# A change to a kernel

A Trainium2 kernel in raw Bass. Each change is traced through the code before it is run; then its result is given, and at the end why.

## The inputs

From the reference program:

~~~python
D_MODEL = 1024
BATCH = 1
SEQ = 512
DEPTH = 2
CHUNK = 64
HGRN_BLOCK = 16
SB_BLOCK = 128
N_EVEN = (DEPTH + 1) // 2
N_ODD = DEPTH // 2
A_HEADS = 4
A_DK = 128
A_DV = 128
A_QK = A_HEADS * A_DK
A_V = A_HEADS * A_DV
B_HEADS = 4
B_HD = 128
B_WIDTH = B_HEADS * B_HD
P_EVEN = 2 * A_QK + 2 * A_V + 3 * B_WIDTH
MIX_EVEN = A_V + B_WIDTH
C_HEADS = 8
C_DQK = 64
C_DV = 128
C_QK = C_HEADS * C_DQK
C_V = C_HEADS * C_DV
C_CONV = 4
P_ODD = 2 * C_QK + 2 * C_V + 2 * C_HEADS
FFN_DIM = 2816
FFN_CONV = 3
EPS = 1e-6
DEPTH_2 = 1
HEAD_DIM = 64
N_HEADS = D_MODEL // HEAD_DIM
N_HEADS_A = N_HEADS // 2
N_HEADS_B = N_HEADS - N_HEADS_A
DILATED_CONFIGS = ((128, 1), (512, 4), (2048, 16))
BLOCK = 128
KV_RANK = D_MODEL // 8
IDX_HEADS = 8
IDX_DIM = 64
IDX_SCALE = (IDX_HEADS * IDX_DIM) ** -0.5
TOPK_MAX = 256
D_FF = -(-8 * D_MODEL // (3 * 256)) * 256
D_IN = sum(SPLITS)
_drawn_inputs = setup_inputs
def setup_inputs(seed=0):
    out = dict(first_inputs(seed))
    for name, value in second_inputs(seed + 1).items():
        if name != "x":
            out[name + "_2"] = value
    return out
def setup_inputs(seed=0):
    import zlib
    import numpy as np
    out = dict(_drawn_inputs(seed))
    spreads = {}
    factors = {'norm_mix_g': 4.187,
     'norm_ffn_g': 4.337,
     'hgrn_norm_g': 7.382,
     'odd_conv_b': 7.48,
     'odd_norm_g': 8.0,
     'ffn_conv_b': 5.152,
     'b_ada_2': 3.361,
     'g_attn_2': 3.771,
     'kv_norm_g_2': 8.0,
     'g_ffn_2': 8.0,
     'g_final_2': 2.791}
    for name, (base, spread) in spreads.items():
        noise = np.random.default_rng([zlib.crc32(name.encode()), seed]).standard_normal(out[name].shape)
        drawn = base * np.exp(spread * noise) if base else spread * noise
        out[name] = jnp.asarray(drawn.astype(out[name].dtype))
    for name, factor in factors.items():
        out[name] = (out[name] * factor).astype(out[name].dtype)
    return out
~~~

## The kernel

This version passes the check below. Parts that the changes do not touch are left out, as marked.

~~~python
from contextlib import ExitStack
import numpy as np
import concourse.bass as bass
from concourse import mybir
F32 = mybir.dt.float32
F32R = mybir.dt.float32r
U8 = mybir.dt.uint8
ALU = mybir.AluOpType
ACT = mybir.ActivationFunctionType
ds = bass.ds
P = 128
D = 1024
T = 512
KT = D // P
NTB = T // P
FF = 2816
FT = FF // P
EPS = 1e-6
CHUNK = 1024
RAW = 2
SPL = 4
TRI = sum(T - P * i for i in range(NTB))
NEG = -1e30
TAKEN = -3e38
TOPK = min(256, T // 4)
N_HEADS = 16
COLS = [("ada_b", 144), ("norm_mix_g", 16), ("norm_ffn_g", 16), ("hgrn_g", 4),
        ("oconv_w", 32), ("oconv_b", 8), ("onorm_g", 8), ("fconv_w", 132), ("fconv_b", 44),
        ("final_g", 8), ("g_attn", 8), ("kv_g", 1), ("g_ffn", 8), ("g_final", 8), ("eps", 1), ("gate_b", 2)]
COL = {}
NCOL = 0
for _name, _n in COLS:
    COL[_name] = NCOL
    NCOL += _n
PHASES = [("even_in", 28, (9, 9, 5, 5)), ("even_out", 8, (2, 2, 2, 2)), ("ffn0", 44, (11, 11, 11, 11)),
          ("down0", 24, (2, 2, 2, 2)), ("odd_in", 24, (4, 4, 4, 4)), ("odd_out", 8, (2, 2, 2, 2)),
          ("ffn1", 44, (11, 11, 11, 11)), ("down1", 24, (2, 2, 2, 2)), ("idx_in", 6, (2, 2, 1, 1)),
          ("attn_in", 16, (5, 5, 3, 3)), ("attn_out", 8, (2, 2, 2, 2)), ("ffn2", 44, (11, 11, 11, 11)),
          ("down2", 24, (2, 2, 2, 2))]
N0, G0 = {}, {}
NCHUNK = 0
_g = (1, 1, 1, 1)
for _name, _n, _u in PHASES:
    N0[_name], G0[_name] = NCHUNK, _g
    NCHUNK += _n
    _g = tuple(a + b for a, b in zip(_g, _u))
ADA_EARLY = 16
ADA_SLOTS = 4
WARM = (1, 2, 3, 10)
DOWN = (8, 8, 6)
# ... lines 51 to 56 stand in the diff
SLOPE_A, SLOPE_B = slopes()
PAIR_J = [[(1, 384), (2, 0), (1, 0), (0, 0)], [(4, 384), (2, 256), (4, 0), (3, 0)]]
HEAD_BANK = [[(0, 0), (1, 0), (2, 0), (1, 384)], [(4, 0), (3, 0), (2, 256), (3, 384)]]
HEAD_PAIRS = 4
# ... lines 61 to 66 stand in the diff
PAIR = 40
EARLY_HEADS = 5
EARLY_ROUNDS = 4
MID_ROUNDS = 8
WIDE_OUT = 3
ATTN_BANK = (0, 1, 2, 0, 3, 1, 2, 3)
SPREAD_BANK = (2, 1, 2, 1, 2, 3, 1, 2)
SPREAD_AFTER = {2: 1, 3: 2, 4: 3, 6: 4, 7: 5}
CONST = [("ident", 128), ("ones", 128), ("neg_incl", 128), ("neg_ones", 128), ("after", 128),
         ("neg", 128), ("zero", 128), ("dist", 512), ("logmult", 512), ("sel", 1024), ("selcol", 64)]
CST = {}
NCONST = 0
for _name, _n in CONST:
    CST[_name] = NCONST
    NCONST += _n
NMASK = 11
def constants():
    p = np.arange(128)[:, None]
    f = np.arange(128)[None, :]
    c = np.zeros((128, NCONST), np.float32)
    c[:, CST["ident"]:][:, :128] = (p == f)
    c[:, CST["ones"]:][:, :128] = 1.0
    c[:, CST["neg_incl"]:][:, :128] = -(p >= f).astype(np.float32)
    c[:, CST["neg_ones"]:][:, :128] = -1.0
    c[:, CST["after"]:][:, :128] = (f > p)
    c[:, CST["neg"]:][:, :128] = NEG
    u = np.arange(512)[None, :]
    dist = p + 384 - u
    c[:, CST["dist"]:][:, :512] = dist
    mult = (dist >= 0) * ((dist <= 128).astype(int) + (dist % 4 == 0) + (dist % 16 == 0))
    c[:, CST["logmult"]:][:, :512] = np.where(mult > 0, np.log(np.maximum(mult, 1)), NEG)
    for h in range(8):
        c[:, CST["selcol"] + 9 * h] = 1.0
        c[h, CST["sel"] + 128 * h:CST["sel"] + 128 * h + 128] = 1.0
        c[32 + h, CST["sel"] + 128 * h:CST["sel"] + 128 * h + 128] = 1.0
    m = np.zeros((128, NMASK, 128), np.float32)
    x = (p ^ f) * (f > p)
    for lv in range(7):
        m[:, lv] = x >= 2 ** lv
    m[:, 7] = p == f
    m[:, 8] = f > p
    m[:, 9] = p >= f
    m[:, 10] = p > f
    return c, m.reshape(128, NMASK * 128).astype(np.uint8)
class Link:
    def __init__(self, eng, sem):
        self.eng, self.sem, self.n = eng, sem, 0
    def __call__(self, ins):
        ins.then_inc(self.sem, 1)
        self.n = self.n + 1
        self.eng.wait_ge(self.sem, self.n)
    def inside(self, i, per):
        self.base = self.n
        self.n = self.base + i * per
    def left(self, count, per):
        self.n = self.base + count * per
def build(nc, x_in, wstream, adastream, c_in, ccol_in, cols_in, const_in, mask_in, gatew_in, wuk_in, wuv_in, out):
    with ExitStack() as ctx:
        def sem(name):
            return ctx.enter_context(nc.semaphore(name))
        def sb(name, shape, dt=F32, where=ctx):
# ... lines 128 to 148 left out
        G = [ctx.enter_context(nc.psum_tensor(f"gemm{i}", [P, T], F32)) for i in range(4)]
# ... lines 150 to 168 left out
        with ExitStack() as r:
# ... lines 170 to 178 left out
            E1 = [QKP[:, TRI * i:TRI * i + TRI] for i in range(3)]
            PP = [work[:].rearrange("p a t -> p (a t)")[:, 0:TRI], PT[:, 12:16, :].rearrange("p a t -> p (a t)")[:, 0:TRI]]
# ... lines 181 to 188 left out
            def stick_parts(h):
                return [(slice(512 * b, min(512 * b + 512, TRI)), SETS[h][b][:, 0:512 if b < 2 else 256]) for b in range(3)]
        with ExitStack() as r:
            sb("o_over_h", [P, 2 * KT * T], F32, r)
            NUM = ada_raw[:].rearrange("p s (a t) -> p (s a) t", t=T)
            OE = sb("o_e", [P, 2, TRI], F32, r)
            OW = sb("o_w", [P, 2, TRI], F32, r)
# ... lines 196 to 218 left out
        with ExitStack() as r:
# ... lines 220 to 222 left out
            SC = sb("b_score", [P, TRI], F32, r)
            DL = sb("b_dist", [P, 1024], F32, r)
            BI = sb("b_bias", [P, 4, TRI], F32, r)
            zmem = ada_raw[:].rearrange("p s n -> p (s n)")
            Z = [zmem[:, TRI * i:TRI * i + TRI] for i in range(3)] + [cact[:].rearrange("p m n -> p (m n)")[:, 0:TRI]]
            PS = sb("b_pt", [P, 2, TRI], F32, r)
# ... lines 229 to 234 left out
            wirow = PS[0:8, 0, 0:T]
# ... lines 236 to 278 left out
        S = {}
        def sig(name):
            if name not in S:
                S[name] = sem(name)
            return S[name]
# ... lines 284 to 371 left out
        def _(pe):
# ... lines 373 to 491 left out
            def norm(r):
# ... lines 493 to 501 left out
                elif r != 6:
# ... lines 503 to 611 left out
            def level(L):
# ... lines 613 to 624 left out
                for h in range(4):
# ... lines 626 to 632 left out
                    elif L == 8:
# ... lines 634 to 855 left out
            for u in range(4):
                tile_chunk(4 + N0["odd_out"] + u, (N0["odd_out"] + u) % SPL, u, 1 + G0["odd_out"][u])
            norm(3)
            tiles("ffn1", 11)
            down("down1", 1)
            norm(4)
            first_tiles("idx_in", FILL["idx_in"])
            bc[0] += 1
            bcast(M[1], bc[0])
            for c in range(2, 6):
                tile_chunk(N0["idx_in"] + c, (N0["idx_in"] + c) % SPL, c % 4, G0["idx_in"][c % 4] + c // 4)
            def index_logits(g):
                if g == 0:
                    pe.wait_ge(sig("x_normed"), KT)
                    pe.wait_ge(gfree[0], G0["attn_in"][0])
                    pe.wait_ge(gfree[3], G0["attn_in"][3])
                else:
                    pe.wait_ge(sig("ix_relu"), 2 * g)
                for a, j in SCORE_ORDER:
                    rows = slice(64 * a, 64 * a + 64)
                    b, o = PAIR_J[a][j]
                    if (a, j) == (1, 1):
                        pe.wait_ge(sig("pair_half"), HEAD_PAIRS + g + 1)
                    mm = pe.matmul(SB5[b][:, o:o + P * (j + 1)], T2[rows, g, j * P:(j + 1) * P], T2[rows, 4, 0:P * (j + 1)],
                                   start=True, stop=True)
                    if (a, j) == (0, 1):
                        mm.then_inc(sig("pair_half"), 1)
                    if j == 0:
                        mm.then_inc(sig(f"pair_mm{a}"), 1)
            def attn_tile(c):
                u = ATTN_BANK[c]
                tile_chunk(N0["attn_in"] + c, (N0["attn_in"] + c) % SPL, u, G0["attn_in"][u] + ATTN_BANK[:c].count(u))
            index_logits(0)
            for j in range(NTB):
                mm = pe.transpose(G[2][:, 8 * j:8 * j + 8], wirow[:, j * P:(j + 1) * P], const("ident")[0:8, 0:8])
            mm.then_inc(sig("wi_t"), 1)
            attn_tile(0)
            index_logits(1)
            attn_tile(1)
            index_logits(2)
            pe.wait_ge(sig("wi_ready"), 1)
            attn_tile(2)
            index_logits(3)
            attn_tile(3)
            pe.wait_ge(sig("ckv_sq"), 1)
            pe.wait_ge(sig("ix_relu"), 8)
            for j in range(NTB):
                mm = pe.matmul(normps[:, j:j + 1], sqt[:, 0, j * P:(j + 1) * P], const("ones")[:, 0:1], start=True, stop=True)
            mm.then_inc(norm_sum, 1)
            attn_tile(4)
            bc[0] += 1
            bcast(rstdps, bc[0])
            for c in range(5, 8):
                attn_tile(c)
            pe.wait_ge(sig("ckv_n"), 1)
            for u in range(4):
                pe.matmul(M[u][:], wuk[:, u, :], T2[:, 5, :], start=True, stop=True).then_inc(sig("kb_mm"), 1)
            for j in range(NTB):
# ... lines 914 to 920 stand in the diff
                    if p == 4:
# ... lines 922 to 928 stand in the diff
                        pe.wait_ge(sig("att_half"), p + 1)
                    if p == 0 and b == 4:
                        pe.wait_ge(gfree[3], G0["attn_out"][3])
                    mm = pe.matmul(SB5[b][:, o:o + P * (j + 1)], T2[rows, q0 + p % 4, j * P:(j + 1) * P],
# ... lines 933 to 946 stand in the diff
                    slot(p, c)
                    for a, i, o in PIECES[c]:
                        z = Z[(2 * p + a) % 4]
                        for j in range(i, NTB):
                            mm = pe.transpose(G[c % 2][:, o + P * (j - i):o + P * (j - i) + P],
                                              z[:, OFF_J[j] + i * P:OFF_J[j] + (i + 1) * P], const("ident"))
                    mm.then_inc(sig("att_t"), 1)
            def inverse_rows(p):
                pe.wait_ge(sig("att_r"), p + 1)
                slot(p, 5)
                for j in range(NTB):
                    for a in range(2):
                        q = 8 * (p % 2) + 4 * a + j
                        mm = pe.matmul(G[1][64 * a:64 * a + 64, j * P:(j + 1) * P], rsm[:, q:q + 1].broadcast_to([P, 64]), const("ident"),
                                       start=True, stop=True)
                        if j == NTB - 1:
                            mm.then_inc(sig("att_t") if a else sig("att_i0"), 1)
            def values(p):
                if p == 0:
# ... lines 966 to 972 stand in the diff
                        h = 2 * (p % 4) + a
                        mm = pe.matmul(G[2][64 * a:64 * a + 64, i * P:T], v[:, i, 64 * h:64 * h + 64],
# ... lines 975 to 994 stand in the diff
            down("down2", 2)
            norm(6)
        @block.vector
        def _(dve):
            link = Link(dve, dve_step)
            diags = [0]
            inverses_done = [0]
            def product_sum(w, c, start, total):
                dve.tensor_tensor_reduce(w, w, c, 1.0, start, ALU.mult, ALU.add, total).then_inc(ada_used, 1)
            def ada_chunks(q, turn, us, c):
                if us[0] == 0:
                    dve.wait_ge(mod_added, q - 3)
                for u in us:
                    dve.wait_ge(ada_loaded[u], 16 * turn + 16)
                    product_sum(ada_raw[:, u, :], c, 0.0, modsum[:, u:u + 1])
                if us[-1] == 3:
                    dve.wait_ge(ada_used, 4 * q + 4)
                    dve.tensor_tensor(modv[:, ds(4 * q, 4)], modsum[:], cols[:, ds(4 * q + COL["ada_b"], 4)], ALU.add).then_inc(mod_added, 1)
            C1, C2 = cact[:, 0, :], cact[:, 1, :]
            def residual(n, m, bank, gate):
                dve.wait_ge(pe_done, n + 1)
                dve.scalar_tensor_tensor(out=X[:, ds(m, 1), :].rearrange("p a t -> p (a t)"), in0=G[bank][:], scalar=modv[:, ds(gate + m, 1)],
                                         in1=X[:, ds(m, 1), :].rearrange("p a t -> p (a t)"), op0=ALU.mult, op1=ALU.add).then_inc(gfree[bank], 1)
            def last_residual(n, m, bank, gate):
                dve.wait_ge(pe_done, n + 1)
                for half, done in ((slice(0, HALF), last_half), (slice(HALF, T), gfree[bank])):
                    dve.scalar_tensor_tensor(out=X[:, m, half], in0=G[bank][:, half], scalar=modv[:, gate + m:gate + m + 1],
                                             in1=X[:, m, half], op0=ALU.mult, op1=ALU.add).then_inc(done, 1)
            def inverse_rms(n, src):
                dve.wait_ge(rms_ready, src)
                return dve.reciprocal(rst[:, 0:n], rms[:, 0:n])
            def ready(ins):
                ins.then_inc(rstd_ready, 1)
                inverses_done[0] += 1
            def spread():
                diags[0] += 1
                dve.wait_ge(rstd_bc, diags[0])
            rms_n = [0]
            borders = [0]
            def border_inverses(c0):
                borders[0] += 1
                rms_n[0] += 1
                dve.wait_ge(rms_ready, rms_n[0])
                ready(dve.reciprocal(rst[:, c0:c0 + 4], rms[:, c0:c0 + 4]))
                dve.wait_ge(bc_half, borders[0])
            def norm(r, fill, g, shift_scale, first_gain=None):
                a = acol[:, 8 * r:8 * r + 8]
                dve.wait_ge(mod_added, shift_scale[1] // 4 - 1)
                link(dve.scalar_tensor_tensor(out=a, in0=modv[:, shift_scale[1]:shift_scale[1] + 8], scalar=1.0, in1=g,
                                              op0=ALU.add, op1=ALU.mult))
                if first_gain is not None:
                    link(dve.tensor_tensor(a, a, first_gain, ALU.mult))
                border_inverses(0 if first_gain is None else 8)
                def scaled(k, part=slice(0, T), done=t_ready, bank=rstdps):
                    dve.scalar_tensor_tensor(out=work[:, k % 4, part], in0=X[:, k, part], scalar=a[:, k:k + 1], in1=bank[:, part],
                                             op0=ALU.mult, op1=ALU.mult).then_inc(done, 1)
                def low(k):
                    dve.wait_ge(hhi_ready, KT * fill + k + 1)
# ... lines 1053 to 1116 left out
            def stick_p(h):
# ... lines 1118 to 1120 left out
                for b, (part, bank) in enumerate(stick_parts(h)):
                    if h == 2 and b == 2:
                        dve.wait_ge(sig("stick_abs"), 1)
                    ins = dve.scalar_tensor_tensor(out=PP[h % 2][:, part], in0=bank, scalar=0.0, in1=E1[h % 3][:, part],
# ... lines 1125 to 1128 left out
                    ins = dve.tensor_tensor(PP[h % 2][:, o], PP[h % 2][:, o], const("after"), ALU.mult)
# ... lines 1130 to 1247 left out
            def ffn(phase, f, conv, group=None, turn=0, c=None, groups=11):
                def bodies(begin, end, ada):
                    with dve.Fori(begin, end) as i:
                        for jj in range(2):
                            if ada:
                                ada_chunks(i + group, i + turn, (2 * jj, 2 * jj + 1), c)
# ... lines 1254 to 1273 left out
            def down(phase, r, gate, group=None, turn=0, gain=False):
# ... lines 1275 to 1278 left out
                for i in range(2):
                    for m in range(4):
# ... lines 1281 to 1285 left out
                        if group is not None and 1 <= 4 * i + m <= 4:
                            q = 4 * i + m - 1
                            ada_chunks(q + group, q + turn, range(4), cact[:, (q + group) // 24, :])
# ... lines 1289 to 1385 left out
                link(dve.tensor_tensor(low, sums[:, :, 32:PAIR], low, ALU.max))
                link(dve.scalar_tensor_tensor(out=floor[:], in0=floor[:], scalar=EPS * P, in1=floor[:], op0=ALU.mult, op1=ALU.mult))
                dve.tensor_tensor(low, sums[:, :, 0:8], low, ALU.add).then_inc(sig("mvar"), 1)
                dve.wait_ge(sig("mrms"), 2)
                dve.reciprocal(rms[:], rst[:]).then_inc(sig("minv_cols"), 1)
                dve.wait_ge(sig("minv_rows"), 1)
                pair_copy(GMR, M[0][0:8, :], 8)
            def normed_head(h):
                dve.wait_ge(sig("minv_bc"), h + 1)
                dve.wait_ge(sig("my"), h + 1)
                dve.tensor_tensor(NUM[:, h, :], NUM[:, h, :], M[SPREAD_BANK[h]][:], ALU.mult).then_inc(sig("mixo"), 1)
            def split_head(h):
                dve.wait_ge(hhi_ready, KT * 4 + h + 1)
                dve.tensor_tensor(Hlo[:, h, :], NUM[:, h, :], Hhi[:, h, :].bitcast(F32), ALU.subtract).then_inc(h_ready, 1)
            mexponents(0)
            mexponents(1)
            for g in range(4):
                mweights(2 * g)
                mweight_sum(2 * g)
                mweights(2 * g + 1)
                if g == 3:
                    pair_copy(GIR, GM[0:EARLY_HEADS, :], EARLY_HEADS)
                mweight_sum(2 * g + 1)
                if g == 3:
                    gated(6)
                else:
                    mexponents(2 * g + 2)
                    gated(2 * g)
                    mexponents(2 * g + 3)
                    gated(2 * g + 1)
                if g == 2:
                    early_variances()
            normed_head(0)
            normed_head(1)
            split_head(0)
            split_head(1)
            normed_head(2)
            normed_head(3)
            split_head(2)
            split_head(3)
            normed_head(4)
            gated(7)
            split_head(4)
            last_variances()
            for h in range(EARLY_HEADS, 8):
                normed_head(h)
                split_head(h)
            clear_squares()
            residual_tiles("odd_out", 3, 64)
            norm(3, 5, col("norm_ffn_g", 8, 8), (72, 80))
            ffn("ffn1", 1, COL["fconv_w"] + 66, 25, 21, C2, 11)
            down("down1", 4, 88, gain=True)
            norm(7, 6, col("g_attn", 0, 8), (96, 104), first_gain=col("final_g", 0, 8))
            normed_x(4, col("final_g", 0, 8), bank=M[1], done=True)
            dve.wait_ge(small_loaded, 96)
            def seg(j, n=None):
                return slice(OFF_J[j], OFF_J[j] + (P * (j + 1) if n is None else n))
            dve.wait_ge(sig("wi_ready"), 1)
# ... lines 1444 to 1450 stand in the diff
                        ins = dve.tensor_scalar(SC[:, seg(j)], Z[h % 2][:, seg(j)], w, None, ALU.mult)
# ... lines 1452 to 1459 stand in the diff
                o = OFF_J[j] + P * j
                ins = dve.copy_predicated(SC[:, o:o + P], masks[:, 8, :], const("neg"))
            link(ins)
            def largest(rounds):
                with dve.Fori(0, rounds) as i:
                    link.inside(i, 2)
                    for j in range(1, NTB):
                        ins = dve.max(top8[:, 8 * j - 8:8 * j], SC[:, seg(j)])
                    link(ins)
                    dve.tensor_copy(rms[:, 31:32], cols[:, 0:1])
                    for j in range(1, NTB):
                        ins = dve.match_replace(SC[:, seg(j)], top8[:, 8 * j - 8:8 * j], SC[:, seg(j)], TAKEN)
                    link(ins)
                link.left(rounds, 2)
            largest(EARLY_ROUNDS)
            spread()
            link(dve.tensor_tensor(T2[:, 5, :], T2[:, 5, :], rstdps[:], ALU.mult))
            dve.tensor_scalar(T2[:, 5, :], T2[:, 5, :], col("kv_g"), None, ALU.mult).then_inc(sig("ckv_n"), 1)
            largest(MID_ROUNDS)
            def excluded():
                dve.tensor_scalar(SC[:, seg(0)], SC[:, seg(0)], 0.5 * NEG, NEG, ALU.is_lt, ALU.mult)
                for j in range(1, NTB):
                    ins = dve.tensor_scalar(SC[:, seg(j)], SC[:, seg(j)], 0.5 * TAKEN, NEG, ALU.is_gt, ALU.mult)
                link(ins)
            def bias(g):
                if g < 8:
                    dve.scalar_tensor_tensor(out=BI[:, g % 4, 0:T], in0=DL[:, 0:T], scalar=-SLOPE_A[g], in1=DL[:, T:2 * T],
                                             op0=ALU.mult, op1=ALU.add).then_inc(sig("att_b"), 1)
                else:
                    for j in range(NTB):
                        ins = dve.scalar_tensor_tensor(out=BI[:, g % 4, seg(j)], in0=DL[:, 384 - P * j:T], scalar=-SLOPE_B[g - 8],
                                                       in1=SC[:, seg(j)], op0=ALU.mult, op1=ALU.add)
# ... lines 1492 to 1502 stand in the diff
                                                   mx[:, q + j:q + j + 1])
                ins.then_inc(sig("att_z"), 1)
                dve.wait_ge(sig("att_z"), g + 1)
                dve.tensor_scalar(nmx[:, q:q + 4], mx[:, q:q + 4], -1.0, None, ALU.mult).then_inc(sig("att_m"), 1)
            def inverse_sums(p):
                dve.wait_ge(sig("att_e"), 2 * p + 2)
                q = 8 * (p % 2)
                dve.reciprocal(rsm[:, q:q + 8], sm[:, q:q + 8]).then_inc(sig("att_r"), 1)
# ... lines 1511 to 1521 stand in the diff
            logits(1)
            rest = TOPK // 8 - EARLY_ROUNDS - MID_ROUNDS
            largest(rest // 2)
            inverse_sums(0)
            logits(2)
            logits(3)
            largest(rest - rest // 2)
            excluded()
            for p in range(8):
                if p + 2 < 8:
                    bias(2 * p + 4)
                if p >= 1:
                    normalised(p - 1)
# ... lines 1535 to 1542 stand in the diff
                    logits(2 * p + 5)
            normalised(7)
            pair_low(7)
            clear_squares()
            residual_tiles("attn_out", 5, 112)
            norm(6, 8, col("g_ffn", 0, 8), (120, 128))
            ffn("ffn2", 2, None)
            down("down2", 6, 136)
            normed_x(7, col("g_final", 0, 8))
        @block.scalar
        def _(act):
            link = Link(act, act_step)
            nrm = [0]
            scaled = [0]
            borders = [0]
            def roots(c0, bias):
                nrm[0] += 1
                act.wait_ge(norm_sum, nrm[0])
                act.activation(rms[:, c0:c0 + 4], normps[:, c0:c0 + 4], ACT.Sqrt, bias=bias, scale=1.0 / D).then_inc(rms_ready, 1)
            def norm(r, fill, shift, table=None):
                roots(0, col("eps"))
                if table is not None:
                    act.preload_act_table(table)
                high_tiles(shift)
            def high_tiles(shift):
                act.wait_ge(t_half, borders[0])
                act.activation(Hhi[:, 0, 0:HALF], work[:, 0, 0:HALF], ACT.Identity, bias=modv[:, shift:shift + 1])
                act.wait_ge(t_ready, scaled[0] + 1)
                act.activation(Hhi[:, 0, HALF:T], work[:, 0, HALF:T], ACT.Identity, bias=modv[:, shift:shift + 1]).then_inc(hhi_ready, 1)
                for k in range(1, KT):
                    act.wait_ge(t_ready, scaled[0] + k + 1)
                    act.activation(Hhi[:, k, :], work[:, k % 4, :], ACT.Identity, bias=modv[:, shift + k:shift + k + 1]).then_inc(hhi_ready, 1)
                scaled[0] += KT
            act.dma_start(ccol, ccol_in).then_inc(c_loaded[0], 16)
            for m in range(2, 4):
                act.dma_start(X[:, 2 * m:2 * m + 2, :], x_in[:, 2 * m:2 * m + 2, :]).then_inc(x_loaded[m], 16)
            act.dma_start(cols[:], cols_in).then_inc(cols_loaded, 16)
            act.dma_start(cst[:, 0:CST["ones"]], const_in[:, 0:CST["ones"]]).then_inc(const_in_sem, 16)
            act.wait_ge(c_loaded[0], 16)
            act.activation(ccol, ccol, ACT.Silu).then_inc(cact_ready, 1)
            for m in (0, 1, 4, 5, 2, 3, 6, 7):
                if m % 2 == 0:
                    act.wait_ge(x_loaded[m // 2], 16)
                act.activation(XN[:, m, :], X[:, m, :], ACT.Square).then_inc(sq_ready, 1)
            act.preload_act_table(ACT.Sqrt)
            def copy_rows(k):
                act.wait_ge(sig("mod_rows"), 4 * k + 4)
                if k >= 2:
                    act.wait_ge(sig("mod_cols"), k - 1)
                act.activation(sqt[:, k % 2, 0:2 * P], MOD_ROWS[k % 2][:, 0:2 * P], ACT.Copy).then_inc(sig("mod_rows_copied"), 1)
            copy_rows(0)
            act.wait_ge(cols_loaded, 16)
            nrm[0] += 1
            act.wait_ge(norm_sum, nrm[0])
            act.activation(rms[:, 0:4], normps[:, 0:4], ACT.Sqrt, bias=col("eps"), scale=1.0 / D).then_inc(rms_ready, 1)
            copy_rows(1)
            for k in range(KT):
                act.wait_ge(t_ready, k + 1)
                act.activation(Hhi[:, k, :], work[:, k % 4, :], ACT.Identity, bias=modv[:, k:k + 1]).then_inc(hhi_ready, 1)
# ... lines 1602 to 1634 left out
            def stick_soft(h):
# ... lines 1636 to 1638 left out
                for b in (2, 0, 1):
                    part, bank = stick_parts(h)[b]
                    ins = act.activation(E1[h % 3][:, part], bank, ACT.Abs)
# ... lines 1642 to 1646 left out
            def stick_weights(h):
                act.wait_ge(sig("stick_r"), h + 1)
                for b, (part, bank) in enumerate(stick_parts(h)):
                    if h >= 2 and b == 2:
                        act.wait_ge(sig("stick_rest"), 1)
                    ins = act.activation(E1[h % 3][:, part], bank, ACT.Exp)
# ... lines 1653 to 1829 left out
            act.activation(floor[:], G[3][:, 0:32], ACT.Copy).then_inc(sig("floor_copied"), 1)
            decays(0)
            decays(1)
            for g in range(4):
                gate_out(2 * g)
                gate_out(2 * g + 1)
                if g == 3:
                    act.preload_act_table(ACT.Sqrt)
                numerators(2 * g)
                if g < 3:
                    decays(2 * g + 2)
                else:
                    head_high(0)
                    head_high(1)
                numerators(2 * g + 1)
                if g == 2:
                    early_sums()
                if g < 3:
                    decays(2 * g + 3)
                if g == 2:
                    early_roots()
            head_high(2)
            head_high(3)
            last_sums()
            head_high(4)
            last_roots()
            for h in range(EARLY_HEADS, 8):
                head_high(h)
            squares(3, "odd_out")
            norm(3, 5, 72, ACT.Gelu_apprx_tanh)
            ffn("ffn1", 1, COL["fconv_w"] + 66, COL["fconv_b"] + 22)
            squares(4, "down1", double_gain)
            act.wait_ge(pe_done, N0["idx_in"])
            act.dma_start(DL[:], const_in[:, CST["dist"]:CST["dist"] + 1024]).then_inc(small_loaded, 16)
            act.dma_start(wuk[:], wuk_in).then_inc(small_loaded, 16)
            act.dma_start(wuv[:], wuv_in).then_inc(small_loaded, 16)
            act.wait_ge(sig("eps_sq_set"), 1)
            roots(8, eps_sq)
            act.activation(sqt[:, 1, :], X[:, KT - 1, :], ACT.Square).then_inc(sq_ready, 1)
            high_tiles(96)
            roots(0, col("eps"))
            for c in range(6):
                act.wait_ge(pe_done, N0["idx_in"] + c + 1)
                if c == 5:
                    link(act.activation(sqt[:, 0, :], G[1][:], ACT.Square))
                if c == 4:
                    act.activation(T2[0:64, 4, :], G[0][0:64, :], ACT.Copy)
                    act.activation(T2[64:128, 4, :], G[0][0:64, :], ACT.Copy)
                    act.activation(wirow, G[0][64:72, :], ACT.Copy, scale=IDX_SCALE).then_inc(gfree[0], 1)
                else:
                    act.activation(T2[:, c, :], G[c % 4][:], ACT.Copy).then_inc(gfree[c % 4], 1)
            act.activation(rms[:, 30:31], cols[:, 0:1], ACT.Copy).then_inc(sig("ckv_sq"), 1)
            act.wait_ge(sig("wi_t"), 1)
            act.activation(wi[:], G[2][:, 0:32], ACT.Copy).then_inc(sig("wi_ready"), 1)
            def evict(chunk, bank, tile, scale=1.0):
                act.wait_ge(pe_done, N0["attn_in"] + chunk + 1)
                act.activation(T2[:, tile, :], G[bank][:], ACT.Copy, scale=scale).then_inc(gfree[bank], 1)
            for g in range(4):
                for a in range(2):
# ... lines 1889 to 1895 stand in the diff
                evict(g, ATTN_BANK[g], 10 + g, 0.125)
            nrm[0] += 1
            act.wait_ge(norm_sum, nrm[0])
            act.activation(rms[:, 0:4], normps[:, 0:4], ACT.Sqrt, bias=col("eps"), scale=1.0 / P).then_inc(rms_ready, 1)
            for u in range(4):
                evict(4 + u, ATTN_BANK[4 + u], 14 + u)
            for u in range(4):
                act.wait_ge(sig("kb_mm"), u + 1)
                act.activation(T2[:, u, :], M[u][:], ACT.Copy).then_inc(sig("kb_copied"), 1)
            for j in range(NTB):
                act.wait_ge(sig("vb_mm"), j + 1)
                act.activation(VB[:, j, :], M[j][:], ACT.Copy).then_inc(sig("vb_copied"), 1)
            for j in range(4):
                if j < 3:
                    act.wait_ge(sig("token_banks"), 12 + j + 1)
                else:
                    act.wait_ge(pe_done, N0["attn_in"] + 12)
                act.activation(VA[:, j, :], G[j][:], ACT.Copy).then_inc(gfree[j], 1)
            def exps(g):
                act.wait_ge(sig("att_m"), g + 1)
                for j in range(NTB):
                    o = slice(OFF_J[j], OFF_J[j] + P * (j + 1))
                    q = 4 * (g % 4) + j
                    ins = act.activation(Z[g % 4][:, o], Z[g % 4][:, o], ACT.Exp, bias=nmx[:, q:q + 1], accum_out=sm[:, q:q + 1])
                ins.then_inc(sig("att_e"), 1)
            def copy_turned(p, pieces):
                if p >= 1 and 0 in pieces:
# ... lines 1923 to 1928 stand in the diff
                        ins = act.activation(dst, G[c % 2][:], ACT.Copy)
                    elif c == 2:
                        ins = act.activation(PS[:, :, 1024:TRI], G[0][:].rearrange("p (a t) -> p a t", a=2), ACT.Copy)
                    else:
                        act.wait_ge(sig("att_i0"), p + 1)
                        if p >= 1:
                            act.wait_ge(sig("att_y"), p)
                        ins = act.activation(rows[:], G[1][:], ACT.Copy)
                    ins.then_inc(sig("att_c"), 1)
            exps(0)
            exps(1)
            for u in range(4):
                evict(12 + u, u % 2, 6 + u, 0.125)
            for p in range(8):
                if p + 1 < 8:
                    exps(2 * p + 2)
                copy_turned(p, (0, 1))
                if p + 1 < 8:
                    exps(2 * p + 3)
                copy_turned(p, (2, 3))
                copy_turned(p, (4, 5))
            squares(5, "attn_out")
            norm(5, 8, 120, ACT.Silu)
            ffn("ffn2", 2, None, None)
            squares(6, "down2")
            roots(0, col("eps"))
    return nc
def tile_chunks(w):
    m = w.shape[1] // 128
    return w.reshape(8, 128, m, 128).transpose(2, 1, 0, 3).reshape(m, 128, 1024)
def token_chunks(w):
    g = w.shape[1] // 512
    return w.reshape(4, 2, 128, g, 512).transpose(3, 0, 2, 1, 4).reshape(4 * g, 128, 1024)
def down_chunks(w):
    t = w.reshape(FT, 128, 8, 128).transpose(2, 1, 0, 3)
    out = np.zeros((8, 3, 128, 8, 128), w.dtype)
    out[:, 0], out[:, 1], out[:, 2, :, :6] = t[:, :, 0:8], t[:, :, 8:16], t[:, :, 16:22]
    return out.reshape(24, 128, 1024)
def pair_tiles(w):
    return w.reshape(D, 2, FT, 128).transpose(0, 2, 1, 3).reshape(D, 2 * FF)
def prepare(i):
    w = i["even_w_in"][0]
    qa, fa, ia, ga, qb, kb, vb = [w[:, 512 * n:512 * n + 512] for n in range(7)]
    o = i["odd_w_in"][0]
    b = i["w_in_2"][0]
    b_qa, b_ka, b_va, b_qb = [b[:, 512 * n:512 * n + 512] for n in range(4)]
    ckv, qi, ki, wi = b[:, 2048:2176], b[:, 2176:2688], b[:, 2688:2752], b[:, 2752:2760]
    heads = [a[:, 128 * h:128 * h + 128] for h in range(4) for a in (qb, kb)]
    chunks = [tile_chunks(np.concatenate([qa, fa], 1)), token_chunks(ia), tile_chunks(ga), token_chunks(vb), tile_chunks(np.concatenate(heads, 1)),
              tile_chunks(i["even_w_out"][0]), tile_chunks(pair_tiles(i["ffn_w_in"][0])), down_chunks(i["ffn_w_out"][0]),
              tile_chunks(o[:, 0:1024]), token_chunks(o[:, 1024:2048]), tile_chunks(o[:, 2048:3072]),
              tile_chunks(i["odd_w_out"][0]), tile_chunks(pair_tiles(i["ffn_w_in"][1])), down_chunks(i["ffn_w_out"][1]),
              tile_chunks(np.concatenate([qi, ki, wi, np.zeros((D, 56), b.dtype), ckv, b_qa, b_ka], 1)), token_chunks(b_va), tile_chunks(b_qb),
              tile_chunks(i["w_out_2"][0]), tile_chunks(pair_tiles(i["w_gu_2"][0])), down_chunks(i["w_down_2"][0])]
    wstream = np.concatenate(chunks, 0)
    assert wstream.shape[0] == NCHUNK
    def ada(a):
        return a.T.reshape(48, 128, 1024)
    adastream = np.concatenate([ada(i["ada_w"][0]), ada(i["ada_w"][1]), ada(i["w_ada_2"][0])], 0)
# ... lines 1988 to 2026 left out
~~~

## The check

Each version is built for the chip and then run in the instruction-level simulator with its race detector on. The run must end, and the outputs must be finite and agree with the reference within bounds. A version can fail by a data race, a semaphore race, a deadlock, NaN or inf, wrong values, a read of memory that it has not written, or a refusal by the build. The simulator fills memory that was never written with NaN and refuses most reads of bytes that still belong to an earlier tile.

## Change 1, to the kernel above

~~~diff
--- before.py
+++ after.py
@@ -51,6 +51,10 @@
 OFF_I = [0, 512, 1024, 896]
 OFF_J = [896, 1024, 512, 0]
 BANK_J = [(1, 384), (2, 0), (1, 0), (0, 0)]
+def copies_by_scalar(p, c):
+    return sum(6 * q + d <= 6 * p + c and (q, d) not in VECTOR_PIECES for q in range(8) for d in range(6))
+def copies_by_vector(p, c):
+    return sum(6 * q + d <= 6 * p + c for q, d in VECTOR_PIECES)
 def slopes():
     s = 2.0 ** (-8.0 * (np.arange(N_HEADS, dtype=np.float32) + 1.0) / N_HEADS)
     return [float(v) for v in s[0::2]], [float(v) for v in s[1::2]]
@@ -61,6 +65,8 @@
 HEAD_ORDER = [(0, 0), (1, 0), (0, 2), (1, 1), (0, 1), (1, 2), (0, 3), (1, 3)]
 SCORE_ORDER = [(0, 3), (1, 3), (0, 1), (1, 2), (0, 2), (1, 1), (0, 0), (1, 0)]
 PIECES = [((0, 0, 0),), ((0, 1, 0), (0, 3, 384)), ((0, 2, 0), (1, 2, 256)), ((1, 0, 0),), ((1, 1, 0), (1, 3, 384))]
+INDEX_SUMS = 8
+VECTOR_PIECES = [(6, 2), (6, 3), (6, 4), (7, 1), (7, 3)]
 IDX_SCALE = 512.0 ** -0.5
 GW = 40
 HALF = T // 2
@@ -914,7 +920,7 @@
                 pe.wait_ge(sig("kb_copied"), j + 1)
                 pe.matmul(M[j][:], T2[:, 5, j * P:(j + 1) * P], wuv[:], start=True, stop=True).then_inc(sig("vb_mm"), 1)
             token_body(N0["attn_in"] + 8, N0["attn_in"] + 8, [g + 2 for g in G0["attn_in"]])
-            def scores(p):
+            def scores(p, part):
                 if p == 0:
                     pe.wait_ge(sig("vb_copied"), 4)
                 else:
@@ -922,7 +928,7 @@
                         pe.wait_ge(gfree[1], G0["attn_out"][1])
                     pe.wait_ge(sig("att_z"), 2 * p)
                 q0, k0 = (10, 14) if p < 4 else (6, 0)
-                for a, j in SCORE_ORDER:
+                for a, j in part:
                     rows = slice(64 * a, 64 * a + 64)
                     b, o = PAIR_J[a][j]
                     if (a, j) == (1, 1):
@@ -933,14 +939,19 @@
                                    T2[rows, k0 + p % 4, 0:P * (j + 1)], start=True, stop=True)
                     if (a, j) == (0, 1):
                         mm.then_inc(sig("att_half"), 1)
-                    if j == 0:
+                    if j == 0 or (a, j) in ((0, 2), (1, 1)):
                         mm.then_inc(sig(f"att_s{a}"), 1)
             def slot(p, c):
                 n = 6 * p + c
                 if n < 2:
                     pe.wait_ge(gfree[n], G0["attn_out"][n])
                 else:
-                    pe.wait_ge(sig("att_c"), n - 1)
+                    copied(p - (c < 2), c - 2 + 6 * (c < 2))
+            def copied(p, c):
+                if (p, c) in VECTOR_PIECES:
+                    pe.wait_ge(sig("vector_parts"), INDEX_SUMS + copies_by_vector(p, c))
+                else:
+                    pe.wait_ge(sig("att_c"), copies_by_scalar(p, c))
             def turn(p, pieces):
                 for c in pieces:
                     pe.wait_ge(sig("att_e"), 2 * p + (1 if c < 2 else 2))
@@ -966,7 +977,9 @@
                     pe.wait_ge(gfree[2], G0["attn_out"][2])
                 else:
                     pe.wait_ge(sig("att_y"), p)
-                pe.wait_ge(sig("att_c"), 6 * p + 5)
+                pe.wait_ge(sig("att_c"), copies_by_scalar(p, 4))
+                if p >= 6:
+                    pe.wait_ge(sig("vector_parts"), INDEX_SUMS + copies_by_vector(p, 4))
                 v = VA if p < 4 else VB
                 for i in range(NTB):
                     for a in range(2):
@@ -975,20 +988,25 @@
                                        PS[:, a, OFF_I[i]:OFF_I[i] + T - P * i], start=(i == 0), stop=(i == NTB - 1))
                         if i == NTB - 1:
                             mm.then_inc(sig(f"att_o{a}"), 1)
-            scores(0)
+            scores(0, SCORE_ORDER)
             for u in range(2):
                 tile_chunk(N0["attn_in"] + 12 + u, (N0["attn_in"] + u) % SPL, u, G0["attn_in"][u] + 3)
-            scores(1)
+            scores(1, SCORE_ORDER)
             for u in range(2):
                 tile_chunk(N0["attn_in"] + 14 + u, (N0["attn_in"] + 2 + u) % SPL, u, G0["attn_in"][u] + 4)
             for p in range(8):
-                turn(p, (0, 1))
+                turn(p, (0, 1) if p < 7 else (1,))
                 if p + 2 < 8:
-                    scores(p + 2)
-                turn(p, (2, 3, 4))
+                    scores(p + 2, SCORE_ORDER[:6])
+                turn(p, (2, 3))
+                if p + 2 < 8:
+                    scores(p + 2, SCORE_ORDER[6:])
+                turn(p, (4,))
                 inverse_rows(p)
+                if p == 6:
+                    turn(7, (0,))
                 values(p)
-            pe.wait_ge(sig("att_c"), 48)
+            pe.wait_ge(sig("att_c"), copies_by_scalar(7, 5))
             tiles("attn_out", 2)
             norm(5)
             tiles("ffn2", 11)
@@ -1444,7 +1462,7 @@
             for h in range(8):
                 dve.wait_ge(sig("ix_relu"), h + 1)
                 if h >= 1:
-                    dve.wait_ge(sig("ix_add"), h)
+                    dve.wait_ge(sig("vector_parts"), h)
                 for j in range(NTB):
                     w = wi[:, 8 * j + h:8 * j + h + 1]
                     if h == 0:
@@ -1452,8 +1470,8 @@
                     else:
                         ins = dve.scalar_tensor_tensor(out=SC[:, seg(j)], in0=Z[h % 2][:, seg(j)], scalar=w, in1=SC[:, seg(j)],
                                                        op0=ALU.mult, op1=ALU.add)
-                ins.then_inc(sig("ix_add"), 1)
-            dve.wait_ge(sig("ix_add"), 8)
+                ins.then_inc(sig("vector_parts"), 1)
+            dve.wait_ge(sig("vector_parts"), 8)
             rms_n[0] += 1
             ready(inverse_rms(4, rms_n[0]))
             for j in range(NTB):
@@ -1492,11 +1510,13 @@
                     ins.then_inc(sig("att_b"), 1)
             def logits(g):
                 q = 4 * (g % 4)
-                dve.wait_ge(sig(f"att_s{g % 2}"), g // 2 + 1)
+                dve.wait_ge(sig(f"att_s{g % 2}"), 2 * (g // 2) + 1)
                 dve.wait_ge(sig("att_b"), g + 1)
                 if g >= 4:
                     dve.wait_ge(sig("att_t"), 6 * (g // 2 - 2) + (5 if g % 2 else 3))
-                for j in range(NTB):
+                for j in range(NTB - 1, -1, -1):
+                    if j == 0:
+                        dve.wait_ge(sig(f"att_s{g % 2}"), 2 * (g // 2) + 2)
                     b, o = PAIR_J[g % 2][j]
                     bi = BI[:, g % 4, 384 - P * j:T] if g < 8 else BI[:, g % 4, seg(j)]
                     ins = dve.tensor_tensor_reduce(Z[g % 4][:, seg(j)], SB5[b][:, o:o + P * (j + 1)], bi, 1.0, TAKEN, ALU.add, ALU.max,
@@ -1511,11 +1531,21 @@
             def normalised(p):
                 dve.wait_ge(sig("att_o0"), p + 1)
                 dve.wait_ge(sig("att_o1"), p + 1)
-                dve.wait_ge(sig("att_c"), 6 * p + 6)
+                dve.wait_ge(sig("att_c"), copies_by_scalar(p, 5))
                 dve.tensor_tensor(sqt[:, p % 2, :], G[2][:], rows[:], ALU.mult).then_inc(sig("att_y"), 1)
             def pair_low(k):
                 dve.wait_ge(hhi_ready, KT * 7 + k + 1)
                 dve.tensor_tensor(Hlo[:, k, :], sqt[:, k % 2, :], Hhi[:, k, :].bitcast(F32), ALU.subtract).then_inc(h_ready, 1)
+            def copy_piece(p, c):
+                dve.wait_ge(sig("att_t"), 6 * p + c + 1)
+                if (p, c) == (7, 1):
+                    dve.wait_ge(sig("att_o0"), 7)
+                    dve.wait_ge(sig("att_o1"), 7)
+                if c == 2:
+                    ins = dve.tensor_copy(PS[:, :, 1024:TRI], G[0][:].rearrange("p (a t) -> p a t", a=2))
+                else:
+                    ins = dve.tensor_copy(PS[:, c // 3, 512 * (c % 3):512 * (c % 3) + 512], G[c % 2][:])
+                ins.then_inc(sig("vector_parts"), 1)
             for g in range(4):
                 bias(g)
             logits(0)
@@ -1535,8 +1565,14 @@
                 if p + 2 < 8:
                     bias(2 * p + 5)
                     logits(2 * p + 4)
+                if p == 7:
+                    copy_piece(7, 1)
+                    copy_piece(7, 3)
                 if p >= 1:
                     pair_low(p - 1)
+                if p == 6:
+                    for c in (2, 3, 4):
+                        copy_piece(6, c)
                 if p + 1 < 8:
                     inverse_sums(p + 1)
                 if p + 2 < 8:
@@ -1889,7 +1925,7 @@
                     act.wait_ge(sig(f"pair_mm{a}"), HEAD_PAIRS + g + 1)
                     h = 2 * g + a
                     if h >= 2:
-                        act.wait_ge(sig("ix_add"), h - 1)
+                        act.wait_ge(sig("vector_parts"), h - 1)
                     act.activation(Z[a][:, 0:512], SB5[3 * a][:], ACT.Relu)
                     act.activation(Z[a][:, 512:1024], SB5[1 + 3 * a][:], ACT.Relu)
                     act.activation(Z[a][:, 1024:TRI], M[2][:, 256 * a:256 * a + 256], ACT.Relu).then_inc(sig("ix_relu"), 1)
@@ -1923,6 +1959,8 @@
                     act.wait_ge(sig("att_o0"), p)
                     act.wait_ge(sig("att_o1"), p)
                 for c in pieces:
+                    if (p, c) in VECTOR_PIECES:
+                        continue
                     act.wait_ge(sig("att_t"), 6 * p + c + 1)
                     if c in (0, 1, 3, 4):
                         dst = PS[:, c // 3, 512 * (c % 3):512 * (c % 3) + 512]
~~~

### Trace

1. The diff, hunk by hunk.
- `copies_by_scalar`, `copies_by_vector`: counts of turned-piece copies up to (p, c), split by engine.
- `INDEX_SUMS = 8`; `VECTOR_PIECES`: (6,2), (6,3), (6,4), (7,1), (7,3) move to the vector engine.
- PE `scores(p, part)`: takes a slice of `SCORE_ORDER`; `att_s{a}` now rises twice per p, after (0,2) or (1,1), and after j = 0.
- `slot`/`copied`: wait on `att_c` or `vector_parts` for banks G[0], G[1].
- `values`: waits on both counters.
- PE main loop: scores split 6 + 2 around `turn(p, (2, 3))`; `turn(7, (0,))` moves before `values(6)`.
- DVE index sums, and ACT relu: `ix_add` becomes `vector_parts`.
- DVE `logits`: j runs 3, 2, 1, 0, with the second `att_s` wait only before j = 0.
- DVE `normalised`: new `att_c` count; `copy_piece` is new, writing PS from G[0]/G[1].
- DVE loop: `copy_piece` calls at p = 6 and p = 7.
- ACT `copy_turned`: skips the vector pieces.

2. Do the copy counters agree? `copies_by_scalar(5,5)` = 36, (6,5) = 42 − 3 = 39, (7,0) = 40, (7,2) = 41, (7,4) = 42, (7,5) = 43. ACT executes (6,0), (6,1), (6,5), (7,0), (7,2), (7,4), (7,5) after the first 36, giving 43. DVE gives 8 index sums, then 9, 10, 11 for (6,2..4), 12 for (7,1), 13 for (7,3). The old wait `n - 1` covered piece n − 2; `copied(p - (c < 2), c - 2 + 6 * (c < 2))` names that same piece. For n = 43 it names (6,5), `att_c` 39. For n = 45 it names (7,1), `vector_parts` 12. The counts hold.

3. Does the early `turn(7, (0,))` upset anything? It follows `inverse_rows(6)`, so its `att_t` increment is still number 43, which is what ACT waits for. Its slot wait is `copied(6, 4)`, `vector_parts` 11, so G[0] is free; it reads Z[2] after `att_e` 15. `values(6)` writes G[2], a different bank.

4. Deadlock at the tail? DVE p = 6: `normalised(5)`, `pair_low(5)`, then three copies. PE `turn(6, (4,))` waits on 9, `inverse_rows(6)` on 10, `turn(7, (0,))` on 11; each copy waits only for `att_t` 39, 40, 41, which PE issues before needing that copy. `exps(14)` and `exps(15)` on ACT need `att_m`, already raised by the logits of p = 5. At p = 7, `normalised(6)` and `copy_piece(7, 1)` need `values(6)`, which precedes `turn(7, (1,))`. `copy_piece(7, 3)` needs `att_t` 46; PE reaches it through `att_c` 40 and `vector_parts` 12. No cycle appears on printed lines.

5. Is PS safe under the vector copies? Overwriting PS for p = 6 needs `values(5)` finished; `normalised(5)` waited for `att_o0` and `att_o1` ≥ 6 earlier on DVE. For (7,1) the explicit waits on 7 stand in `copy_piece`. `values` waits for both engines, 39 − 1 = 38 and 11 at p = 6, 42 and 13 at p = 7. The operands are an fp32 PSUM read and an fp32 SBUF write on VectorE, legal.

6. Is `vector_parts` itself sound? Only DVE raises it. ACT waits at most 6, DVE 8 after its own eighth, PE 9 to 13. One producer, in order.

7. Now `logits` against the split `scores`. `PAIR_J[0]` = (1,384), (2,0), (1,0), (0,0) for j = 0..3. So for a = 0, j = 2 sits in `SB5[1]` columns 0–383 and j = 0 in the same `SB5[1]`, columns 384–511: together 512 fp32, one 2 KiB bank. `PAIR_J[1]` puts j = 2 and j = 0 together in `SB5[4]` likewise. `SB5[2]` holds (0,1) in columns 0–255 and (1,1) in 256–511.

8. Formerly `att_s0` rose only after (0,0). `SCORE_ORDER` is (0,3), (1,3), (0,1), (1,2), (0,2), (1,1), (0,0), (1,0), so by then banks 0, 1, 2 were fully written, (1,1) included, and only (1,0) in bank 4 remained. DVE read for a = 0 met no PE write in its banks.

9. First trip, `scores(0, SCORE_ORDER)`: `att_s0` becomes 1 after (0,2). `logits(0)` waits for `2 * 0 + 1` = 1 and may read j = 3 (bank 0), j = 2 (bank 1), j = 1 (bank 2) before its wait for 2. PE meanwhile still has (1,1) into bank 2 and (0,0) into bank 1. Does anything hold PE? (1,1) waits only for `att_half`, raised by PE's (0,1); (0,0) has no wait. No DVE increment from `logits(0)` lies before them. This trip may be masked if DVE arrives late after its `bias` work, but no wait supplies that order.

10. Middle trip, p = 2: `scores(4, SCORE_ORDER[:6])` raises `att_s0` to 9, then `turn(2, (2, 3))`, then `scores(4, SCORE_ORDER[6:])`. `logits(8)` waits for `att_s0` ≥ 9, `att_b` ≥ 9 and `att_t` ≥ 12 + 3 = 15, met after piece 2. DVE then reads j = 3 from bank 0 and j = 2 from bank 1. PE at that time does piece 3, whose slot waits for ACT's copy of (2,1), and then (0,0) into bank 1. The head of the second `scores(4, ...)` call waits `att_z` ≥ 8, already met through `logits(7)`; `logits(8)` raises it to 9 only after j = 0. So PE's write to bank 1 and DVE's j = 2 read of bank 1 are unordered.

11. Could disjoint columns excuse it? The Trainium skill's PSUM page says two engines on one bank × quadrant at once raise `PSUM_COLLISION` even at disjoint columns; hardware does not arbitrate. Both accesses span all 128 partitions, so every quadrant meets. The wait before j = 0 orders the bytes of j = 0 only. For a = 1 the same holds: `att_s1` odd comes after (1,1), then j = 2 is read in bank 4 while (1,0) may be written there; here `att_t` ≥ 6p + 5 puts later odd logits behind `turn(p, (4,))`, which follows (1,0), so the even heads and the first pairs are the exposed ones.

12. Does the value come out right otherwise? Each logit byte read follows its own matmul, `att_z` rises after the last, and `mx` is per column, so reversing j changes no value.

13. Weighing: counters, deadlock and PS reuse close. What stays open is the PSUM bank shared by j = 2 and j = 0, with bank 2 in the first pairs besides. It recurs for even heads, and no printed wait separates the two engines. The forecast is a data race as a PSUM bank conflict; the residual doubt is whether the timing of a given schedule keeps the two accesses apart and whether the detector judges by bank or by bytes.

Verdict before the run: it fails with a data race (chance of passing: 23 in 100).

### Result

The version failed with a data race.

~~~text
PsumBankConflict: PSUM bank conflict (core 0): DVE READ(mix1) and the earlier PE WRITE(mix1) both use PSUM bank 5, partitions 0-31, and nothing orders them: the earlier instruction is PE instruction #5896 and engine DVE is only synchronized with PE instructions through #5894.
Prior Instruction I-5018 :  PE Matmult out=[dt.float32@mix1_set+384:[[512, 128], [1, 128]]] in=[dt.float32@b_t2_set+7168:[[9216, 64], [1, 128]], dt.float32@b_t2_set+5120:[[9216, 64], [1, 128]]] start_tensor_calc=True stop_tensor_calc=True tile_size=(64, 128) tile_position=(0, 0)  update:S[att_s0]++1
Current Instruction I-8057 : DVE TENSOR_TENSOR_REDUCE_ADD_MAX out=[dt.float32@ada_raw_set+512:[[4096, 128], [1, 384]], dt.float32@b_mx_set+2:[[16, 128], [1, 1]]] in=[dt.float32@mix1_set:[[512, 128], [1, 384]], dt.float32@b_bias_set+128:[[5120, 128], [1, 384]], -300000000000000000000000000000000000000, 1] isa_opcode=174 verify=True op_name=TENSOR_TENSOR_REDUCE_ADD_MAX rd1_en=True subdim=0 shape=CustomDveShape.TTSS imm2=0.0 row=2 perf_max=0 stateful=False 
~~~

## Trying a fix

Step 9 found this, on the first trip: `mx+2` and bias offset 128 identify `logits(0)`, j = 2, reading mix1; PE #5896, writing `mix1_set+384`, is (0,0), beyond DVE's #5894. The second `att_s` wait must precede j = 2, which also covers bank 2's (1,1).

~~~diff
--- before.py
+++ after.py
@@ -1516,5 +1516,5 @@
                     dve.wait_ge(sig("att_t"), 6 * (g // 2 - 2) + (5 if g % 2 else 3))
                 for j in range(NTB - 1, -1, -1):
-                    if j == 0:
+                    if j == 2:
                         dve.wait_ge(sig(f"att_s{g % 2}"), 2 * (g // 2) + 2)
                     b, o = PAIR_J[g % 2][j]
~~~

Before the second count, DVE reads only j = 3, alone in `SB5[0]` or `SB5[3]`. The second `att_s0` follows (0,0), hence (1,1); the second `att_s1` follows (1,0). Counts are unchanged, and PE's remaining score products wait for no logit of that pair, so moving the wait adds no cycle. The vector copies at p = 6 and 7 could still show a fault that this conflict hid, though their counts close. Chance of passing: 86 in 100.

The patched version passed the check.

The run bears out the moved wait, though not on a chip. It cures the fault: even heads' j = 2 follows (0,0), and early odd heads' j = 2 follows (1,0). Early j = 2 and j = 1 reads are given up; only j = 3 stays early. "identify `logits(0)`" is too strong: both offsets also fit `logits(4)`; the write's T2 tiles 10 and 14 give p = 0. That j = 3 has its banks to itself rests on `SB5`, whose definition is left out. No hunk of change 1 was tested alone.

## Why change 1 failed

The deciding rule is on the Trainium skill's PSUM page, and the message applies it to accesses that nothing orders: two engines in one bank and quadrant at the same time collide even at disjoint columns. Before the change, `att_s0` rose only after (0,0), so an even head's reads began after the last write to their banks. If the accesses overlapped on a chip, the page gives a `PSUM_COLLISION` error and says that a colliding reader mostly gets wrong data. This kernel was not run on one.

The trace in hindsight. The forecast was right. Steps 7 and 9 decided it, and step 11 supplied the bank rule; these hold.

The result settles both doubts of step 13: the check judges by bank, since the two column ranges are disjoint, and it objects because "nothing orders them", so late arrival of DVE excuses nothing. The message shows the first trip of step 9; the middle trip of step 10 does not appear in it.

The further exposures, bank 2 with (1,1) in the first pairs and bank 4 with (1,0) for early odd heads, are closed in the patched version by the same wait before j = 2.

To carry over. When a change lets a reader on another engine start after only some matmuls of a group, list which later matmuls still write each PSUM bank and quadrant it reads, disjoint columns included. Unless another wait already orders them, place the wait for those matmuls before the first such read, not only before the read of the columns written last.
